# Reordering the tail of the output projection and the head of the routing phase: table-turning schedule, layer-norm pipelining, and which engine makes the first query-weight remainders

A Trainium2 kernel in raw Bass, reviewed for correctness before it was run.

## The reference

~~~python
import jax
import jax.numpy as jnp
from jax import lax
import numpy as np
D_MODEL = 2048
BATCH = 1
SEQ = 512
DEPTH = 1
SB_HEADS = 16
SB_HEAD_DIM = 64
SB_WIDTH = SB_HEADS * SB_HEAD_DIM
SB_BLOCK = 128
RWKV_HEADS = 16
RWKV_HEAD_DIM = 64
RWKV_WIDTH = RWKV_HEADS * RWKV_HEAD_DIM
DECAY_LORA = 64
ICLR_LORA = 64
GATE_LORA = 160
N_SHIFT_MIX = 6
GN_EPS = 64e-5
IN_COLS = 3 * SB_WIDTH + 4 * RWKV_WIDTH + 2 * D_MODEL
IN_SPLITS = (SB_WIDTH, 2 * SB_WIDTH, 3 * SB_WIDTH,
             3 * SB_WIDTH + RWKV_WIDTH, 3 * SB_WIDTH + 2 * RWKV_WIDTH,
             3 * SB_WIDTH + 3 * RWKV_WIDTH, 3 * SB_WIDTH + 4 * RWKV_WIDTH,
             3 * SB_WIDTH + 4 * RWKV_WIDTH + D_MODEL)
PEER_HEADS = 8
PEER_TOPK = 16
N_KEYS = 128
N_EXPERTS = N_KEYS * N_KEYS
PEER_KEY_DIM = 256
PEER_CHUNK = 128
PLE_DIM = 256
LN_EPS = 1e-5
DEEPNORM_ALPHA = (2 * DEPTH) ** 0.25
DEEPNORM_BETA = (8 * DEPTH) ** -0.25
kernel_name = 'hybrid_stickbreak_rwkv7_peer_block'
def _layer_norm(x, g, b):
    xf = x.astype(jnp.float32)
    mu = jnp.mean(xf, axis=-1, keepdims=True)
    var = jnp.mean(jnp.square(xf - mu), axis=-1, keepdims=True)
    return ((xf - mu) * lax.rsqrt(var + LN_EPS) * g + b).astype(x.dtype)
def _shift_lerp(z, mu):
    prev = jnp.pad(z, ((0, 0), (1, 0), (0, 0)))[:, :-1]
    return z + (prev - z) * mu
def _stick_breaking_attention(q, k, v):
    b, t, h, dh = q.shape
    n_blocks = t // SB_BLOCK
    scale = dh ** -0.5
    q_blocks = q.reshape(b, n_blocks, SB_BLOCK, h, dh).transpose(1, 0, 3, 2, 4)
    k_t = k.transpose(0, 2, 1, 3)
    v_t = v.transpose(0, 2, 1, 3)
    key_pos = jnp.arange(t)
    starts = jnp.arange(n_blocks) * SB_BLOCK
    def block(args):
        q_blk, start = args
        z = jnp.einsum('bhqd,bhkd->bhqk', q_blk, k_t).astype(jnp.float32) * scale
        q_pos = start + jnp.arange(SB_BLOCK)
        causal = key_pos[None, :] < q_pos[:, None]
        log_keep = jnp.where(causal, jax.nn.log_sigmoid(-z), 0.0)
        log_later = lax.cumsum(log_keep, axis=3, reverse=True) - log_keep
        w = jnp.where(causal, jnp.exp(jax.nn.log_sigmoid(z) + log_later), 0.0)
        return jnp.einsum('bhqk,bhkd->bhqd', w.astype(v_t.dtype), v_t)
    out = lax.map(block, (q_blocks, starts))
    return out.transpose(1, 0, 3, 2, 4).reshape(b, t, h * dh)
def _rwkv7_scan(r, log_w, k, v, a_vec, b_vec):
    bsz, _, h, n = r.shape
    def step(state, inp):
        r_t, lw_t, k_t, v_t, a_t, b_t = inp
        sa = jnp.einsum('bhvk,bhk->bhv', state, a_t)
        state = (state * jnp.exp(lw_t)[:, :, None, :]
                 + sa[..., None] * b_t[:, :, None, :]
                 + v_t[..., None] * k_t[:, :, None, :])
        return state, jnp.einsum('bhvk,bhk->bhv', state, r_t)
    xs = tuple(z.astype(jnp.float32).transpose(1, 0, 2, 3) for z in (r, log_w, k, v, a_vec, b_vec))
    _, y = lax.scan(step, jnp.zeros((bsz, h, n, n), jnp.float32), xs)
    return y.transpose(1, 0, 2, 3)
def _rwkv7_time_mix(r_in, k_in, v_in, c_in, mu, w0, w_lora1, w_lora2, a0, a_lora1, a_lora2,
                    g_lora1, g_lora2, k_k, k_a, r_k, lnx_w, lnx_b):
    bsz, t, _ = r_in.shape
    def heads(z):
        return z.reshape(bsz, t, RWKV_HEADS, RWKV_HEAD_DIM)
    r = _shift_lerp(r_in, mu[0])
    k = _shift_lerp(k_in, mu[1])
    v = _shift_lerp(v_in, mu[2])
    xw = _shift_lerp(c_in, mu[3])
    xa = _shift_lerp(c_in, mu[4])
    xg = _shift_lerp(c_in, mu[5])
    w = -jax.nn.softplus(-(w0 + jnp.tanh(xw @ w_lora1) @ w_lora2)) - 0.5
    log_decay = -jnp.exp(w.astype(jnp.float32))
    a = jax.nn.sigmoid(a0 + (xa @ a_lora1) @ a_lora2)
    g = jax.nn.sigmoid(xg @ g_lora1) @ g_lora2
    kk = heads(k * k_k).astype(jnp.float32)
    kk = kk / jnp.maximum(jnp.sqrt(jnp.sum(kk * kk, axis=-1, keepdims=True)), 1e-12)
    k = k * (1.0 + (a - 1.0) * k_a)
    rh, kh, vh, ah = heads(r), heads(k), heads(v), heads(a)
    y = _rwkv7_scan(rh, heads(log_decay), kh, vh, -kk, kk * ah)
    mean = jnp.mean(y, axis=-1, keepdims=True)
    var = jnp.mean(jnp.square(y - mean), axis=-1, keepdims=True)
    y = ((y - mean) * lax.rsqrt(var + GN_EPS)).reshape(bsz, t, RWKV_WIDTH) * lnx_w + lnx_b
    bonus = jnp.sum(rh * kh * r_k, axis=-1, keepdims=True) * vh
    y = y.astype(r_in.dtype) + bonus.reshape(bsz, t, RWKV_WIDTH)
    return y * g
def _peer_ffn(x, w_q, sub_keys, expert_u, expert_v):
    bsz, t, d = x.shape
    q = (x @ w_q).reshape(bsz, t, PEER_HEADS, 2, PEER_KEY_DIM // 2)
    s = jnp.einsum('bthcd,cnd->bthcn', q, sub_keys).astype(jnp.float32)
    top_s, top_i = lax.top_k(s, PEER_TOPK)
    cand_s = top_s[..., 0, :, None] + top_s[..., 1, None, :]
    cand_i = top_i[..., 0, :, None] * N_KEYS + top_i[..., 1, None, :]
    cand_s = cand_s.reshape(bsz, t, PEER_HEADS, PEER_TOPK * PEER_TOPK)
    cand_i = cand_i.reshape(bsz, t, PEER_HEADS, PEER_TOPK * PEER_TOPK)
    best_s, best_pos = lax.top_k(cand_s, PEER_TOPK)
    expert_idx = jnp.take_along_axis(cand_i, best_pos, axis=-1)
    gate = jax.nn.softmax(best_s, axis=-1)
    n_chunks = (bsz * t) // PEER_CHUNK
    n_sel = PEER_HEADS * PEER_TOPK
    xs = x.reshape(n_chunks, PEER_CHUNK, d)
    idx = expert_idx.reshape(n_chunks, PEER_CHUNK, n_sel)
    gs = gate.reshape(n_chunks, PEER_CHUNK, n_sel).astype(x.dtype)
    def chunk(args):
        xc, ic, gc = args
        u = jnp.take(expert_u, ic, axis=0)
        act = jax.nn.gelu(jnp.einsum('cd,cjd->cj', xc, u), approximate=False) * gc
        return jnp.einsum('cj,cjd->cd', act, jnp.take(expert_v, ic, axis=0))
    return lax.map(chunk, (xs, idx, gs)).reshape(bsz, t, d)
def setup_inputs(seed: int = 0) -> dict:
    key = jax.random.key(seed)
    ks = jax.random.split(key, 32)
    f32 = jnp.float32
    L = DEPTH
    def nrm(k, shape, scale):
        return jax.random.normal(k, shape, f32) * scale
    return {
        'x': nrm(ks[0], (BATCH, SEQ, D_MODEL), 1.0),
        'p': nrm(ks[1], (DEPTH, BATCH, SEQ, PLE_DIM), 1.0),
        'w_in': nrm(ks[2], (L, D_MODEL, IN_COLS), D_MODEL ** -0.5),
        'rwkv_mu': jax.random.uniform(ks[3], (L, N_SHIFT_MIX, RWKV_WIDTH), f32),
        'rwkv_w0': jax.random.uniform(ks[4], (L, RWKV_WIDTH), f32, -2.0, 1.0),
        'rwkv_w_lora1': nrm(ks[5], (L, RWKV_WIDTH, DECAY_LORA), RWKV_WIDTH ** -0.5),
        'rwkv_w_lora2': nrm(ks[6], (L, DECAY_LORA, RWKV_WIDTH), 0.1 * DECAY_LORA ** -0.5),
        'rwkv_a0': nrm(ks[7], (L, RWKV_WIDTH), 0.1),
        'rwkv_a_lora1': nrm(ks[8], (L, RWKV_WIDTH, ICLR_LORA), RWKV_WIDTH ** -0.5),
        'rwkv_a_lora2': nrm(ks[9], (L, ICLR_LORA, RWKV_WIDTH), 0.5 * ICLR_LORA ** -0.5),
        'rwkv_g_lora1': nrm(ks[10], (L, RWKV_WIDTH, GATE_LORA), RWKV_WIDTH ** -0.5),
        'rwkv_g_lora2': nrm(ks[11], (L, GATE_LORA, RWKV_WIDTH), GATE_LORA ** -0.5),
        'rwkv_k_k': 0.85 + nrm(ks[12], (L, RWKV_WIDTH), 0.05),
        'rwkv_k_a': 1.0 + nrm(ks[13], (L, RWKV_WIDTH), 0.05),
        'rwkv_r_k': nrm(ks[14], (L, RWKV_HEADS, RWKV_HEAD_DIM), 0.1),
        'rwkv_lnx_w': 1.0 + nrm(ks[15], (L, RWKV_WIDTH), 0.02),
        'rwkv_lnx_b': nrm(ks[16], (L, RWKV_WIDTH), 0.02),
        'w_up_a': nrm(ks[17], (L, SB_WIDTH, D_MODEL), SB_WIDTH ** -0.5),
        'w_up_b': nrm(ks[18], (L, RWKV_WIDTH, D_MODEL), RWKV_WIDTH ** -0.5),
        'w_o': nrm(ks[19], (L, D_MODEL, D_MODEL), DEEPNORM_BETA * D_MODEL ** -0.5),
        'ln1_w': 1.0 + nrm(ks[20], (L, D_MODEL), 0.02),
        'ln1_b': nrm(ks[21], (L, D_MODEL), 0.02),
        'peer_w_q': nrm(ks[22], (L, D_MODEL, PEER_HEADS * PEER_KEY_DIM), D_MODEL ** -0.5),
        'peer_sub_keys': nrm(ks[23], (L, 2, N_KEYS, PEER_KEY_DIM // 2), (PEER_KEY_DIM // 2) ** -0.5),
        'peer_u': nrm(ks[24], (L, N_EXPERTS, D_MODEL), D_MODEL ** -0.5),
        'peer_v': nrm(ks[25], (L, N_EXPERTS, D_MODEL), DEEPNORM_BETA),
        'ple_w_gate': nrm(ks[26], (L, D_MODEL, D_MODEL), D_MODEL ** -0.5),
        'ple_w_proj': nrm(ks[27], (L, PLE_DIM, D_MODEL), DEEPNORM_BETA * PLE_DIM ** -0.5),
        'ln2_w': 1.0 + nrm(ks[28], (L, D_MODEL), 0.02),
        'ln2_b': nrm(ks[29], (L, D_MODEL), 0.02),
    }
def reference(x, p, w_in, rwkv_mu, rwkv_w0, rwkv_w_lora1, rwkv_w_lora2, rwkv_a0, rwkv_a_lora1,
              rwkv_a_lora2, rwkv_g_lora1, rwkv_g_lora2, rwkv_k_k, rwkv_k_a, rwkv_r_k, rwkv_lnx_w,
              rwkv_lnx_b, w_up_a, w_up_b, w_o, ln1_w, ln1_b, peer_w_q, peer_sub_keys, peer_u, peer_v,
              ple_w_gate, ple_w_proj, ln2_w, ln2_b):
    bsz, t, _ = x.shape
    for i in range(DEPTH):
        proj = x @ w_in[i]
        sb_q, sb_k, sb_v, rw_r, rw_k, rw_v, rw_c, gate_a, gate_b = jnp.split(proj, IN_SPLITS, axis=-1)
        y_a = _stick_breaking_attention(
            sb_q.reshape(bsz, t, SB_HEADS, SB_HEAD_DIM),
            sb_k.reshape(bsz, t, SB_HEADS, SB_HEAD_DIM),
            sb_v.reshape(bsz, t, SB_HEADS, SB_HEAD_DIM)) @ w_up_a[i]
        y_b = _rwkv7_time_mix(
            rw_r, rw_k, rw_v, rw_c, rwkv_mu[i], rwkv_w0[i], rwkv_w_lora1[i], rwkv_w_lora2[i],
            rwkv_a0[i], rwkv_a_lora1[i], rwkv_a_lora2[i], rwkv_g_lora1[i], rwkv_g_lora2[i],
            rwkv_k_k[i], rwkv_k_a[i], rwkv_r_k[i], rwkv_lnx_w[i], rwkv_lnx_b[i]) @ w_up_b[i]
        mixed = (jax.nn.sigmoid(gate_a) * y_a + jax.nn.sigmoid(gate_b) * y_b) @ w_o[i]
        x = _layer_norm(DEEPNORM_ALPHA * x + mixed, ln1_w[i], ln1_b[i])
        ffn = _peer_ffn(x, peer_w_q[i], peer_sub_keys[i], peer_u[i], peer_v[i])
        ple = jax.nn.sigmoid(x @ ple_w_gate[i]) * (p[i] @ ple_w_proj[i])
        x = _layer_norm(DEEPNORM_ALPHA * x + ffn + ple, ln2_w[i], ln2_b[i])
    return x
_drawn_inputs = setup_inputs
def setup_inputs(seed=0):
    import zlib
    import numpy as np
    out = dict(_drawn_inputs(seed))
    spreads = {}
    factors = {'rwkv_w_lora1': 4.77,
     'rwkv_w_lora2': 4.732,
     'rwkv_k_k': 4.881,
     'rwkv_lnx_w': 3.706,
     'rwkv_lnx_b': 4.149,
     'ln2_w': 2.735,
     'ln2_b': 2.851}
    for name, (base, spread) in spreads.items():
        noise = np.random.default_rng([zlib.crc32(name.encode()), seed]).standard_normal(out[name].shape)
        drawn = base * np.exp(spread * noise) if base else spread * noise
        out[name] = jnp.asarray(drawn.astype(out[name].dtype))
    for name, factor in factors.items():
        out[name] = (out[name] * factor).astype(out[name].dtype)
    return out
~~~

## The kernel before

This version passed the check below.

Parts that the change does not touch are left out, as marked.

~~~python
import itertools
import math
from contextlib import ExitStack
import concourse.bass as bass
from concourse import mybir
P = 128
T = 512
D = 2048
KT = D // P
NB = T // P
IN_COLS = 11264
F32 = mybir.dt.float32
F32R = mybir.dt.float32r
U32 = mybir.dt.uint32
ALU = mybir.AluOpType
ACT = mybir.ActivationFunctionType
AX = mybir.AxisListType.X
def semaphores(nc, ctx, prefix):
    made = []
    def sem(name):
        made.append(nc.alloc_semaphore(prefix + name))
        return made[-1]
# ... lines 23 to 67 left out
LATE = KT
IN_SCAN = 4
EARLY = IN_COLS // P - 2 * LATE
TURNED = EARLY + 16
MOVED_BESIDE_RWKV = 16
MOVED = 38
# ... lines 74 to 83 left out
def project_in(nc, x, w_in, proj_t, expert_u, turned_d, xt):
    GW = 256
    NQ = EARLY
    Q = 4
# ... lines 88 to 90 left out
    with ExitStack() as ctx:
        sem = semaphores(nc, ctx, "a_")
        def sb(name, shape, dt=F32):
            return ctx.enter_context(nc.sbuf_tensor("a_" + name, shape, dt))
# ... lines 95 to 101 left out
        ps = ctx.enter_context(nc.psum_tensor("a_ps", [P, 8, T], F32))
# ... lines 103 to 226 left out
class Late:
    KQ, Q = 4, KT // 4
# ... lines 229 to 278 left out
L = 64
NC = T // L
HD = 64
W = 1024
MB = W // P
H = W // HD
OFF_R = 3 * W
PARAMS = ["rwkv_w0", "rwkv_a0", "rwkv_k_k", "rwkv_k_a", "rwkv_r_k", "rwkv_lnx_w", "rwkv_lnx_b"]
DECAY = -math.exp(-0.5)
def rwkv_prepare(nc, proj_t, rwkv_mu, vecs, w_lora1, w_lora2, a_lora1, a_lora2, g_lora1, g_lora2,
# ... lines 289 to 291 left out
    with ExitStack() as ctx:
        def sb(name, shape, dt=F32):
            return ctx.enter_context(nc.sbuf_tensor("b_" + name, shape, dt))
# ... lines 295 to 329 left out
        ps = ctx.enter_context(nc.psum_tensor("b_ps", [P, 8, T], F32))
# ... lines 331 to 336 left out
        FIRST = 4
        AFTER = {"lora": 4, "gate": 2, "square": 2, "bonus": 2, "turned": 1}
        PER_HEADS = sum(AFTER.values()) - AFTER["lora"]
# ... lines 340 to 345 left out
        NV = 6 + len(PARAMS)
# ... lines 347 to 438 left out
        def _(pe):
# ... lines 440 to 445 left out
            for m in range(MB):
                pe.wait_ge(s["dve"], p1dve.at(m, "shift"))
                st, en = m == 0, m == MB - 1
                pe.matmul(ps[0:64, 0, :], w1[:, m, :], x3[:, m % 2, 0, :], start=st, stop=en)
# ... lines 450 to 468 left out
            for m in range(MB):
# ... lines 470 to 479 left out
                pieces(m, "square")
                pe.wait_ge(s["act"], ac_.at(m, "norm"))
                pe.wait_ge(s["dve"], dv_.at(m, "rk_part"))
                pe.matmul(ps[:, 3, :], ones[:, :], tmp[:, :], start=True, stop=True).then_inc(s["pe"], 1)
# ... lines 484 to 554 left out
        def _(dve):
# ... lines 556 to 579 left out
            for m in range(MB):
# ... lines 581 to 598 left out
                pieces(m, "square")
                dve.wait_ge(s["act"], ac_.at(m, "norm"))
                c.then("norm_max", dve.tensor_scalar(nrm[:, :], nrm[:, :], 1e-12, None, ALU.max))
                c.then("norm_inv", dve.reciprocal(nrm[:, :], nrm[:, :]))
# ... lines 603 to 663 left out
def rwkv_scan(nc, xg_d, gb_d, vk_d, decay_d, wt_d, y_d, proj_t, w_in, xt):
    R = 4
    with ExitStack() as ctx:
        def sb(name, shape, dt=F32):
            return ctx.enter_context(nc.sbuf_tensor("s_" + name, shape, dt))
# ... lines 669 to 677 left out
        ps = ctx.enter_context(nc.psum_tensor("s_ps", [P, 8, T], F32))
        MH = MB // 2
        X, S = (ps[:, n:n + 2, 0:T // 2].rearrange("p h (m j) -> p h m j", j=HD) for n in (0, 4))
        U = X
        late = Late(sb, sem, w_in, proj_t, xt, [ps[:, 2 + n, :] for n in range(2)], IN_COLS // P - IN_SCAN, IN_SCAN, 3, 4)
        assert late.pieces == 2 * NC
        AHEAD = 3
        Y = ps[:, 6, :].rearrange("p (m j) -> p m j", j=HD)
# ... lines 686 to 801 left out
        def _(dve):
            for e in range(2):
                dve.memset(vk[0][rows(e), e, 0, :, :], 0.0).then_inc(zeroed, 1)
            dve.wait_ge(const, 2)
            for u in range(R):
                for e in range(2):
# ... lines 808 to 828 left out
NPAIR = MB
EXP_LN_SET = 6
def attention_and_inverse(nc, proj_t, at_d, gx_d, wt_d, w_in, xt, expert_u, raw_d):
# ... lines 832 to 834 left out
    TOTAL = sum(width)
    BLOCKS = LATE - IN_SCAN
    PIECES = BLOCKS * Late.Q
    AFTER = {"sums0": 1, "sums1": 1, "scores0": 2, "scores1": 2}
    PER_PAIR = sum(AFTER.values())
    assert PER_PAIR * NPAIR == PIECES
    with ExitStack() as ctx:
        def sb(name, shape, dt=F32):
            return ctx.enter_context(nc.sbuf_tensor("d_" + name, shape, dt))
# ... lines 844 to 854 left out
        ps = ctx.enter_context(nc.psum_tensor("d_ps", [P, 8, T], F32))
        re = [sb(f"re{e}", [P, TOTAL]) for e in range(2)]
        late = Late(sb, sem, w_in, proj_t, xt, [ps[:, 6 + n, :] for n in range(2)], IN_COLS // P - LATE, BLOCKS, 2, 3)
        RR, WR, Q = late.RR, late.WR, late.Q
# ... lines 859 to 874 left out
        BESIDE = PIECES * 5 // 6
# ... lines 876 to 913 left out
        def _(pool):
# ... lines 915 to 921 left out
            def causal(tile, done):
                pool.affine_select(out=tile[:, :, 0:P], in_=tile[:, :, 0:P], compare_op=ALU.is_gt, fill=0.0,
                                   base=0, pattern=[[0, NB], [1, P]], channel_multiplier=-1).then_inc(done, 1)
            def first(p, e):
                if p >= 1:
                    pool.wait_ge(sum_done[e], p)
# ... lines 928 to 946 left out
        def _(pe):
# ... lines 948 to 970 left out
            def values(p, e):
# ... lines 972 to 977 left out
                mm.then_inc(out_done[e], 1)
            def pieces(first, count):
                for i in range(first, first + count):
                    late.multiply(pe, i)
            pe.wait_ge(const, 5)
            scores(0, 0)
            scores(0, 1)
# ... lines 985 to 997 left out
        def _(act):
            def scale(p):
                act.wait_ge(qkv_in[p % 2], 48 * (p // 2 + 1))
                act.activation(qs[p % 2][:, :], qkv[p % 2][:, 0, :], ACT.Copy, scale=HD ** -0.5).then_inc(scaled, 1)
            def first(p, e):
                act.wait_ge(v_turned[e], p + 1)
                act.wait_ge(z_done[e], p + 1)
# ... lines 1005 to 1014 left out
                act.wait_ge(abs_done[e], p + 1)
                act.activation(na[e][:, :], na[e][:, :], ACT.Exp, scale=-1.0).then_inc(exp_done[e], 1)
                act.wait_ge(exp_done[e], p + 1)
                act.activation(na[e][:, :], na[e][:, :], ACT.Ln, bias=1.0).then_inc(ln_done[e], 1)
# ... lines 1019 to 1025 left out
            def third(p, e):
# ... lines 1027 to 1030 left out
                act.copy(oc[p % 2][r, :], ps[r, 3 * e, :]).then_inc(copied[e], 1)
            def upper(first, end):
                for i in range(first, min(end, PIECES)):
                    late.upper(act, i)
# ... lines 1035 to 1056 left out
        def _(dve):
            def pieces(first, end):
                for i in range(first, end):
                    late.lower(dve, i)
# ... lines 1061 to 1064 left out
GN_EPS = 64e-5
LN_EPS = 1e-5
ALPHA = 2 ** 0.25
GATE_A, GATE_B = 7 * MB, 7 * MB + KT
def finish_and_mix(nc, y_d, cols_d, bonus_d, gate_d, proj_t, at_d, yb2, w_up_a, w_up_b, w_o, ctx_mixed, ctx_next):
    GB, GW, G = 2, 256, D // 256
    AHEAD, SLOTS, OPEN_B, BANKS, TURN_AT = 5, 8, 3, 6, 6
# ... lines 1072 to 1075 left out
    MERGED = units.index((1, 0))
    with ExitStack() as ctx_rows:
        y, sq, gate, bonus = (ctx_rows.enter_context(nc.sbuf_tensor("m_" + n, [P, MB, T], F32))
                              for n in ("y", "sq", "gate", "bonus"))
    mixed = [ctx_mixed.enter_context(nc.sbuf_tensor(f"mixed_{p}", [P, KT, T], F32R)) for p in ("hi", "lo")]
    at2 = [ctx_next.enter_context(nc.sbuf_tensor(f"m_at{p}", [P, MB, T], F32R)) for p in range(2)]
    next_w = [[z[:, MB // 2 * u:MB // 2 * (u + 1), :] for u in range(2)] for z in at2]
    raw_ring = [ctx_next.enter_context(nc.sbuf_tensor(f"m_raw{q}", [P, MB * GW], F32)) for q in range(3)]
# ... lines 1084 to 1087 left out
    with ExitStack() as ctx:
        def sb(name, shape, dt=F32):
            return ctx.enter_context(nc.sbuf_tensor("m_" + name, shape, dt))
# ... lines 1091 to 1098 left out
        ps = ctx.enter_context(nc.psum_tensor("m_ps", [P, 8, T], F32))
# ... lines 1100 to 1179 left out
        def _(pe):
            for v, (s, j) in enumerate(units):
                if v == TURN_AT:
                    pe.wait_ge(const, 2)
                    pe.wait_ge(norm_.sem, norm_.at(NB - 1, "norm"))
                    for m in range(MB):
                        if m >= 2:
# ... lines 1187 to 1194 left out
                for k in range(MB):
                    if j == 0:
                        pe.wait_ge(yb_lo if s else at_lo, k + 1)
                    mm = product(pe, ps[:, v % BANKS, :], [w[p][v % 3][:, k, :] for p in range(2)],
                                 [z[:, k, :] for z in (yb2 if s else at2)], k == 0, k == MB - 1)
                mm.then_inc(made, 1)
        def raw_of(eng, v):
            gi, b = divmod(v, GB)
            eng.wait_ge(raw_in[gi % 3], 16 * (gi // 3 + 1))
            if v >= 3:
                eng.wait_ge(made, v - 2)
            return raw[gi % 3][:, :, b * P:(b + 1) * P]
        def lo_part(eng, v):
# ... lines 1208 to 1216 left out
        A_DONE = units.index((0, KT - 1)) + 1
        def next_part(eng, part, q):
            gi = len(groups) + q
            eng.wait_ge(raw_in[gi % 3], 16 * (gi // 3 + 1))
            eng.wait_ge(made, A_DONE)
            if part == "lo":
                eng.wait_ge(next_hi, q + 1)
# ... lines 1224 to 1226 left out
        def _(act):
# ... lines 1228 to 1235 left out
            def square(n):
                act.wait_ge(centre_.sem, centre_.at(n, "centre"))
                act.activation(sq[:, n, :], y[:, n, :], ACT.Square).then_inc(squared, 1)
            def root(n):
# ... lines 1240 to 1260 left out
            for m in range(MB):
                act.wait_ge(turned, m + 1)
                act.activation(yb[:, m, :], ps[:, BANKS + m % 2, :], ACT.Identity, bias=col[:, 12, m:m + 1],
                               scale=col[:, 11, m:m + 1]).then_inc(scaled, 1)
                if m in (2, 5):
                    open_a(1 + m // 3)
# ... lines 1267 to 1295 left out
        def _(dve):
            def heads(t, n):
                return t[:, n, :].rearrange("p (h j) -> p h j", j=HD)
            def each(t, n):
                return t[:, n, :].unsqueeze(2).broadcast_to([P, H, HD])
            def centre(n):
                c = Turn(dve, centre_, n)
                dve.wait_ge(y_in[n], 16)
# ... lines 1304 to 1306 left out
            def spread(n):
# ... lines 1308 to 1310 left out
                c.mark("var", dve.tensor_scalar(var[:, n, :], var[:, n, :], 1.0 / HD, GN_EPS, ALU.mult, ALU.add))
            def norm(n):
                c = Turn(dve, norm_, n)
                dve.wait_ge(rooted, n + 1)
                c.then("inv", dve.reciprocal(var[:, n, :], var[:, n, :]))
                c.mark("norm", dve.tensor_tensor(heads(y, n), heads(y, n), each(var, n), ALU.mult))
            def gate_a(j):
                dve.wait_ge(made, units.index((0, j)) + 1)
                dve.wait_ge(ga_open, j + 1)
                dve.tensor_tensor(ga[:, j % SLOTS, :], ps[:, units.index((0, j)) % BANKS, :], ga[:, j % SLOTS, :],
                                  ALU.mult).then_inc(ga_gated, 1)
            def combine(v, j):
                dve.wait_ge(made, v + 1)
                dve.wait_ge(gb_open, j + 1)
                one, two = ga[:, j % SLOTS, :], gb[:, j % OPEN_B, :]
# ... lines 1326 to 1389 left out
class Norm:
    def __init__(self, nc, ctx, prefix, sem, early=False):
        self.rings = NB if early else 2
        self.early = early
        self.stats = [ctx.enter_context(nc.sbuf_tensor(f"{prefix}_stats{u}", [P, 4, 6], F32)) for u in range(self.rings)]
        self.mv = [ctx.enter_context(nc.sbuf_tensor(f"{prefix}_mv{u}", [P, 3], F32)) for u in range(self.rings)]
# ... lines 1396 to 1398 left out
        self.root, self.centred = sem("root"), sem("centred")
    def stats_of(self, dve, n, part, x):
        return dve.bn_stats(self.stats[n % self.rings][:, part, :], x[:, 512 * part:512 * (part + 1)])
    def moments(self, dve, n, x):
# ... lines 1403 to 1408 left out
        c.mark("eps", dve.tensor_scalar(mv[:, 1:2], mv[:, 1:2], LN_EPS, None, ALU.add))
    def inverse(self, dve, n):
        mv = self.mv[n % self.rings]
        c = Turn(dve, self.inverted, n)
        dve.wait_ge(self.root, n + 1)
        c.then("inv", dve.reciprocal(mv[:, 1:2], mv[:, 1:2]))
        c.mark("less", dve.scalar_tensor_tensor(mv[:, 2:3], mv[:, 0:1], -1.0, mv[:, 1:2], ALU.mult, ALU.mult))
    def scale(self, dve, n, x, gain, shift):
        c = Turn(dve, self.steps, n)
        dve.wait_ge(self.centred, n + 1)
        c.then("gain", dve.tensor_tensor(x, x, gain, ALU.mult))
        c.mark("shift", dve.tensor_tensor(x, x, shift, ALU.add))
    def vector(self, dve, n, x, gain, shift):
        self.moments(dve, n, x)
        self.inverse(dve, n)
        self.scale(dve, n, x, gain, shift)
    def take_root(self, act, n):
        mv = self.mv[n % self.rings]
        act.wait_ge(self.measured.sem, self.measured.at(n, "eps"))
        act.activation(mv[:, 1:2], mv[:, 1:2], ACT.Sqrt).then_inc(self.root, 1)
    def centre(self, act, n, x):
        mv = self.mv[n % self.rings]
        act.wait_ge(self.inverted.sem, self.inverted.at(n, "less"))
        act.activation(x, x, ACT.Identity, bias=mv[:, 2:3], scale=mv[:, 1:2]).then_inc(self.centred, 1)
    def scalar(self, act, n, x):
        self.take_root(act, n)
# ... lines 1435 to 1441 left out
def out_project(nc, mixed, w, raw, w_o, x, ln_w, ln_b, x1_d, expert_u, turned_d, query_raw, query_in, w_q):
    GW, G = 512, D // 512
    KQ = 4
    PIECES = G * (KT // KQ)
    with ExitStack() as ctx:
        def sb(name, shape, dt=F32):
            return ctx.enter_context(nc.sbuf_tensor("o_" + name, shape, dt))
# ... lines 1449 to 1455 left out
        ps = ctx.enter_context(nc.psum_tensor("o_ps", [P, 8, T], F32))
        const, x_in, ln_in, w_hi, w_lo = sem("const"), sem("x_in"), sem("ln_in"), sem("w_hi"), sem("w_lo")
        raw_in = [sem(f"raw_in{u}") for u in range(3)]
        made, added, turned, stored = sem("made"), sem("added"), sem("turned"), sem("stored")
        x2_hi, x2_lo = sem("x2_hi"), sem("x2_lo")
        u_in, u_turned, u_stored = [sem(f"u_in{r}") for r in range(2)], sem("u_turned"), sem("u_stored")
        block = ctx.enter_context(nc.Block())
        uv = turn_view(expert_u)
        wv = out_weights(w_o)
        @block.gpsimd
        def _(pool):
            Setup(pool, const).identity(ident)
        @block.sync
        def _(sp):
            def load_u(i):
                if i >= 2:
                    sp.wait_ge(u_turned, 4 * (i - 1))
                for a in range(4):
                    sp.dma_start(u_raw[i % 2][32 * a:32 * a + 32, :, :], uv[EARLY + i, a]).then_inc(u_in[i % 2], 16)
            def store_u(i):
                sp.wait_ge(u_turned, 4 * i + 4)
                sp.dma_start(turned_d[EARLY + i], u_turn[:, :, :]).then_inc(u_stored, 16)
            for q in range(3):
                sp.sem_inc(raw_in[q], 16)
            for q in range(PIECES):
                if q >= 3:
                    sp.wait_ge(w_lo, q - 2)
                    sp.dma_start(raw[q % 3], wv[q // KQ, q % KQ]).then_inc(raw_in[q % 3], 16)
                if q == 2:
                    sp.dma_start(res[:, :, :], x.rearrange("o (n p) d -> p (o n) d", p=P)).then_inc(x_in, 16)
                if q == 6:
                    sp.dma_start(gain[:, :], ln_w.partition_broadcast(P)).then_inc(ln_in, 16)
                    sp.dma_start(shift[:, :], ln_b.partition_broadcast(P)).then_inc(ln_in, 16)
                if q >= 3:
                    store_u(q - 3)
                if q >= 1:
                    load_u(q - 1)
            store_u(PIECES - 3)
            load_u(PIECES - 1)
            store_u(PIECES - 2)
            store_u(PIECES - 1)
            sp.dma_start(first_query(query_raw), query_weights(w_q)[0][:, :, 0:P]).then_inc(query_in, 16)
            for n in range(NB):
                sp.wait_ge(norm.steps.sem, norm.steps.at(n, "shift"))
                sp.dma_start(x1_d[n * P:(n + 1) * P, :], res[:, n, :]).then_inc(stored, 16)
            sp.wait_ge(stored, 16 * NB)
            sp.wait_ge(u_stored, 16 * PIECES)
        @block.tensor
        def _(pe):
            for q in range(PIECES):
                g, kq = divmod(q, KQ)
                pe.wait_ge(w_lo, q + 1)
                for n in range(NB):
                    j = NB * g + n
                    if kq == 0 and j >= 8:
                        pe.wait_ge(added, j - 7)
                    for k in range(KQ):
                        d = KQ * kq + k
                        mm = product(pe, ps[:, j % 8, :], [z[:, d, n * P:(n + 1) * P] for z in mixed],
                                     [w[p][q % 2][:, k, :] for p in range(2)], d == 0, d == KT - 1)
                    mm.then_inc(made, 1)
            pe.wait_ge(const, 2)
            pe.wait_ge(added, G * NB)
            for n in range(NB):
                pe.wait_ge(norm.steps.sem, norm.steps.at(n, "shift"))
                for k in range(0, KT, 4):
                    j = (n * KT + k) // 4
                    if j >= 8:
                        pe.wait_ge(x2_lo, j - 7)
                    for i in range(4):
                        t = pe.transpose(ps[:, j % 8, i * P:(i + 1) * P], res[:, n, (k + i) * P:(k + i + 1) * P],
                                         ident[:, :])
                    t.then_inc(turned, 1)
        def part_of(eng, part, q):
            eng.wait_ge(raw_in[q % 3], 16 * (q // 3 + 1))
            if q >= 2:
                eng.wait_ge(made, NB * (q - 1))
            if part == "lo":
                eng.wait_ge(w_hi, q + 1)
# ... lines 1535 to 1539 left out
        def _(act):
# ... lines 1541 to 1543 left out
            def keep(n):
                for k in range(0, KT, 4):
                    act.wait_ge(turned, (n * KT + k) // 4 + 1)
                    split(nc.scalar, nc.vector, "hi", *turned_of(n, k), x2_hi)
            for n in range(NB):
                norm.take_root(act, n)
            norm.centre(act, 0, res[:, 0, :])
            for n in range(NB):
                if n + 1 < NB:
                    norm.centre(act, n + 1, res[:, n + 1, :])
                keep(n)
        @block.vector
        def _(dve):
            dve.sem_inc(w_lo, 2)
            dve.wait_ge(x_in, 16)
            def add(g):
                for n in range(NB):
                    j = NB * g + n
                    c = slice(GW * g, GW * (g + 1))
                    dve.wait_ge(made, NB * ((g + 1) * KQ - 1) + n + 1)
                    dve.scalar_tensor_tensor(res[:, n, c], res[:, n, c], ALPHA, ps[:, j % 8, :],
                                             ALU.mult, ALU.add).then_inc(added, 1)
                if g < G - 1:
                    dve.wait_ge(added, NB * (g + 1))
                    for n in range(NB):
                        norm.stats_of(dve, n, g, res[:, n, :])
            def turn_u(i):
                dve.wait_ge(u_in[i % 2], 64 * (i // 2 + 1))
                if i >= 1:
                    dve.wait_ge(u_stored, 16 * i)
                for c in range(4):
                    turn(dve, u_turn[:, 4 * c:4 * c + 4, :], u_raw[i % 2], c).then_inc(u_turned, 1)
            for q in range(2, PIECES):
                part_of(dve, "lo", q)
                if q % KQ == 1:
                    add(q // KQ - 1)
                turn_u(q - 2)
            turn_u(PIECES - 2)
            turn_u(PIECES - 1)
            add(G - 1)
            dve.wait_ge(added, G * NB)
            dve.wait_ge(ln_in, 32)
            def keep_rest(n):
                for k in range(0, KT, 4):
                    dve.wait_ge(x2_hi, (n * KT + k) // 4 + 1)
                    split(nc.scalar, nc.vector, "lo", *turned_of(n, k), x2_lo)
            for n in range(NB):
                norm.moments(dve, n, res[:, n, :])
            for n in range(NB):
                norm.inverse(dve, n)
            for n in range(NB):
                norm.scale(dve, n, res[:, n, :], gain[:, :], shift[:, :])
                if n >= 1:
                    keep_rest(n - 1)
            keep_rest(NB - 1)
PH = 8
TOPK = 16
NKEY = 128
LEAST = -3.0e38
SEL = PH * TOPK
PD = 256
FOLD = 4
FEW = P // FOLD
FETCH = P + FEW
DENSE = T - FETCH
JOBS = SEL + SEL // FOLD
KEPT = 3
def route(nc, x2, w_q, sub_keys, p_in, w_gate, w_proj, x1_d, found, gates, fetch_idx, fetch_gates, base_d, xs_d,
          expert_u, raw_d, query_raw, query_in):
    GW = 256
    NJ = 2 * PH
    CW, CG, KQ, KP = 512, D // 512, 4, PD // P
    PIECE = KT // KQ + 1
    NR = CG * PIECE
    with ExitStack() as ctx:
        def sb(name, shape, dt=F32):
            return ctx.enter_context(nc.sbuf_tensor("f_" + name, shape, dt))
# ... lines 1621 to 1645 left out
        ps = ctx.enter_context(nc.psum_tensor("f_ps", [P, 8, T], F32))
# ... lines 1647 to 1669 left out
        def part_of(eng, part, j):
# ... lines 1671 to 1674 left out
                eng.wait_ge(raw_in[u], 16 * (j // 4 + 1))
            if j >= 2:
                eng.wait_ge(q_made, j - 1)
            if part == "lo":
                eng.wait_ge(w_hi, j + 1)
            here = first_query(query_raw) if j == 0 else raw[u][:, :, (j % 2) * P:(j % 2 + 1) * P]
            split(nc.scalar, nc.gpsimd, part, here, w[0][j % 2][:, :, :],
                  w[1][j % 2][:, :, :], w_hi if part == "hi" else w_lo)
        def depth(r):
            return KP if r % PIECE == PIECE - 1 else KQ
        def raw_piece(r):
            whole = raw[(r // 2) % 2][:, :, :].rearrange("p k c -> p (k c)").rearrange("p (h k c) -> p h k c", h=2, c=CW)
            return whole[:, r % 2, 0:depth(r), :]
        def w_piece(h, r):
            return w[h][r % 2][:, :, :].rearrange("p k c -> p (k c)").rearrange("p (k c) -> p k c", c=CW)[:, 0:depth(r), :]
        def piece_of(eng, part, r):
            eng.wait_ge(piece_in[r % 4], 16 * (r // 4 + 1))
            if r < 2:
                eng.wait_ge(q_made, NJ - 1 + r)
            else:
                g, kq = divmod(r - 2, PIECE)
# ... lines 1696 to 1704 left out
        @block.gpsimd
        def _(pool):
            c = Setup(pool, const)
            c.identity(ident)
            c.step(pool.iota(iota[:, :], pattern=[[1, TOPK]], base=0, channel_multiplier=0))
            assert c.n == 3
            for j in range(NJ):
                part_of(pool, "lo", j)
            def base(g):
                for n in range(NB):
                    pool.wait_ge(opened, g * NB + n + 1)
                    pool.wait_ge(pj_kept, g * NB + n + 1)
                    pool.tensor_tensor(pj[n][:, :], sg[n][:, :], pj[n][:, :], ALU.mult).then_inc(multiplied, 1)
# ... lines 1718 to 1725 left out
        def _(sp):
            for g in range(NJ // 2):
# ... lines 1728 to 1731 left out
                if g == 0:
                    sp.dma_start(keys[:, :, :], sub_keys.rearrange("o c n d -> n (o c) d")).then_inc(keys_in, 16)
                    sp.dma_start(pin, p_in.rearrange("o q (n p) d -> p (o q n) d", p=P)).then_inc(p_in_done, 16)
                for h in range(2):
                    move_u(sp, expert_u, raw_d, 2 * MOVED + 2 * g + h, u_moved)
# ... lines 1737 to 1750 left out
            for r in range(NR):
                if r < 4:
                    sp.wait_ge(w_lo, NJ - 2 + 2 * (r // 2))
                else:
                    sp.wait_ge(g_lo, r - 3)
# ... lines 1756 to 1770 left out
            sp.wait_ge(xs_stored, 16 * 32)
            sp.wait_ge(u_moved, 64 * 2 * (NKEY - TURNED - MOVED))
            for n in range(NB):
                sp.wait_ge(base_stored[n], 16 * CG)
        @block.tensor
        def _(pe):
            pe.wait_ge(const, 2)
            pe.wait_ge(keys_in, 16)
            for c in range(2):
                t = pe.transpose(ps[:, 7, c * P:(c + 1) * P], keys[:, c, :], ident[:, :])
            t.then_inc(keys_turned, 1)
            pe.wait_ge(p_in_done, 16)
            for k in range(KP):
                for n in range(NB):
                    t = pe.transpose(ps[:, 4 + k, n * P:(n + 1) * P], pin[:, n, k * P:(k + 1) * P], ident[:, :])
                t.then_inc(p_turned, 1)
            def scores(j):
                pe.wait_ge(q_kept, j + 1)
                if j == 0:
                    pe.wait_ge(keys_kept, 1)
                    pe.wait_ge(pt_lo, KP)
                if j >= 4:
                    pe.wait_ge(s_kept, j - 3)
# ... lines 1794 to 1797 left out
            for j in range(NJ):
                pe.wait_ge(w_lo, j + 1)
                if j >= 4:
                    pe.wait_ge(q_kept, j - 3)
                for k in range(KT):
                    mm = product(pe, ps[:, j % 4, :], [w[p][j % 2][:, k, :] for p in range(2)],
                                 [x2[p][:, k, :] for p in range(2)], k == 0, k == KT - 1)
                mm.then_inc(q_made, 1)
                if j >= 1:
                    scores(j - 1)
            scores(NJ - 1)
            pe.wait_ge(q_kept, NJ)
            for r in range(NR):
                g, kq = divmod(r, PIECE)
                pe.wait_ge(g_lo, r + 1)
                for n in range(NB):
# ... lines 1814 to 1816 left out
                    if kq == PIECE - 1:
                        if g == 0:
                            pe.wait_ge(s_kept, NJ - 3 + n)
                        else:
                            pe.wait_ge(pj_kept, (g - 1) * NB + n + 1)
# ... lines 1822 to 1835 left out
        def _(act):
            part_of(act, "hi", 0)
            part_of(act, "hi", 1)
            act.wait_ge(keys_turned, 1)
            act.copy(keys_t[:, :, :].rearrange("p c n -> p (c n)"), ps[:, 7, 0:2 * P]).then_inc(keys_kept, 1)
            for k in range(KP):
                act.wait_ge(p_turned, k + 1)
                split(nc.scalar, nc.vector, "hi", ps[:, 4 + k, :], pt[0][:, k, :], pt[1][:, k, :], pt_hi)
            for j in range(NJ + 1):
# ... lines 1845 to 1859 left out
            def scale_x1(g):
                for n in range(NB):
                    act.wait_ge(x1c_in[n], 16 * (g + 1))
                    act.activation(x1c[n], x1c[n], ACT.Copy, scale=ALPHA).then_inc(x1_scaled, 1)
            def open_gates(g):
                for n in range(NB):
# ... lines 1866 to 1885 left out
                    keep_projection(g - 1)
                    scale_x1(g - 1)
            scale_x1(CG - 1)
            open_gates(CG - 1)
        @block.vector
        def _(dve):
            dve.wait_ge(const, 3)
            dve.tensor_copy(iota_f[:, :], iota[:, :]).then_inc(hd.sem, 1)
            for k in range(KP):
                dve.wait_ge(pt_hi, k + 1)
                split(nc.scalar, nc.vector, "lo", ps[:, 4 + k, :], pt[0][:, k, :], pt[1][:, k, :], pt_lo)
            def top16(c, which, keys_of, rest_of, out, out_i):
                def each(name, make, wait=True):
# ... lines 1899 to 1972 left out
def gate_matrix(nc, found, gates, gate_d, grid_last, last_stored, xs_d, xs):
    QUAD = 4
    NQ = P // QUAD
    SKIP = (FETCH - P) // QUAD
    UNITS = DENSE // QUAD
    RING = 4
    with ExitStack() as ctx:
        def sb(name, shape, dt=F32):
            return ctx.enter_context(nc.sbuf_tensor("g_" + name, shape, dt))
# ... lines 1982 to 1991 left out
        ps = ctx.enter_context(nc.psum_tensor("g_ps", [P, 8, T], F32))
# ... lines 1993 to 2006 left out
        def _(sp):
# ... lines 2008 to 2010 left out
            for n in range(NB - 2):
                sp.wait_ge(grid_kept, NQ * (n + 1) - SKIP)
                first = FETCH - P if n == 0 else 0
                t = P * (n + 1) - FETCH
                sp.dma_start(gv[:, :, t + first:t + P], grid[n % 2][:, :, first:P]).then_inc(grid_stored[n], 16)
            sp.wait_ge(xs_in, 32)
            for stored in grid_stored:
                sp.wait_ge(stored, 16)
        @block.tensor
        def _(pe):
            pe.wait_ge(const, 2)
            for n in range(NB - 1):
                for i, z in enumerate((found[0], found[1], gates)):
                    t = pe.transpose(ps[:, n, i * P:(i + 1) * P], z[:, n + 1, :], ident[:, :])
                t.then_inc(turned, 1)
            for u in range(UNITS):
# ... lines 2027 to 2031 left out
                for i in range(QUAD):
                    mm = pe.matmul(ps[:, 4 + u % RING, i * P:(i + 1) * P], left[u % RING][:, i, :],
                                   right[u % RING][:, i, :], start=True, stop=True)
                mm.then_inc(made, 1)
        @block.scalar
        def _(act):
            for n in range(NB - 1):
                act.wait_ge(turned, n + 1)
                act.copy(by_choice[n][:, :, :].rearrange("p c t -> p (c t)"), ps[:, n, 0:3 * P])
                act.activation(minus[n][:, :], ps[:, n, 0:P], ACT.Copy, scale=-1.0).then_inc(kept, 1)
            act.wait_ge(named, 1)
            act.wait_ge(kept, NB - 1)
            def ones_of(u):
# ... lines 2045 to 2051 left out
                if u >= RING:
                    act.wait_ge(made, u - RING + 1)
                act.activation(right[u % RING][:, :, :], apart[r % 2][:, :, :], ACT.Relu, bias=1.0, scale=-1.0)\
                   .then_inc(right_made, 1)
            ones_of(2)
            for u in range(UNITS):
                n, v = divmod(u + SKIP, NQ)
                if by_act(u + 3) and u + 3 < UNITS:
                    ones_of(u + 3)
                act.wait_ge(made, u + 1)
                if n >= 2 and v == 0:
                    act.wait_ge(grid_stored[n - 2], 16)
# ... lines 2064 to 2069 left out
        def _(dve):
            dve.wait_ge(const, 3)
            dve.tensor_copy(iota_f[:, :], iota[:, :]).then_inc(named, 1)
            dve.wait_ge(named, 1)
            for u in range(UNITS):
                n, v = divmod(u + SKIP, NQ)
                dve.wait_ge(kept, n + 1)
                if u >= RING:
                    dve.wait_ge(made, u - RING + 1)
                for i in range(QUAD):
                    t = v * QUAD + i
# ... lines 2081 to 2088 left out
def experts(nc, x1_d, xs, gate_d, grid_last, last_stored, fetch_idx, fetch_gates, expert_u, turned_d, raw_d, expert_v,
            yt, yt_last, y_fetch):
    STEPS = NKEY
    GRP, Q = 4, 4
    GROUPS = STEPS // GRP
    CH, ADDED = KT, KT - KEPT
    HB = 2
    YB = 8 - HB - KEPT
    AR, RR, UR, VR, WR = 7, 4, 3, 2, 3
    SLOTS = (1, 2, 3, 5, 6, 7, 9, 10, 11, 13)
    EARLY_STEPS, LATE_USES, SPLIT = 4, 22, DENSE - P
    with ExitStack() as ctx:
        def sb(name, shape, dt=F32, side="left"):
            return ctx.enter_context(nc.sbuf_tensor("h_" + name, shape, dt, side=side))
# ... lines 2103 to 2113 left out
        ps = ctx.enter_context(nc.psum_tensor("h_ps", [P, 8, T], F32))
# ... lines 2115 to 2154 left out
        def _(sp):
            def load_u(h):
                s = h // 2
                if h >= UR:
# ... lines 2159 to 2282 left out
        def _(dve):
            def turn_u(s, q):
                if not is_raw(s):
                    return
# ... lines 2287 to 2313 left out
            def add(y):
# ... lines 2315 to 2320 left out
                if y < CH:
                    dve.tensor_copy(out, made).then_inc(y_added, 1)
                else:
                    dve.tensor_tensor(out, out, made, ALU.add).then_inc(y_added, 1)
            def use_row(r):
                of_u, j = use(r)
# ... lines 2327 to 2387 left out
def finish(nc, yt, yt_last, y_first, y_few, base_d, ln_w, ln_b, out_d):
    with ExitStack() as ctx:
        def sb(name, shape, dt=F32):
            return ctx.enter_context(nc.sbuf_tensor("r_" + name, shape, dt))
# ... lines 2392 to 2397 left out
        ps = ctx.enter_context(nc.psum_tensor("r_ps", [P, 8, T], F32))
# ... lines 2399 to 2410 left out
        def _(sp):
            for n in range(NB):
                sp.dma_start(base[n][:, :], base_d[n * P:(n + 1) * P, :]).then_inc(base_in[n], 16)
                if n == 1:
                    sp.dma_start(gain[:, :], ln_w.partition_broadcast(P)).then_inc(ln_in, 16)
                    sp.dma_start(shift[:, :], ln_b.partition_broadcast(P)).then_inc(ln_in, 16)
            for n in range(NB):
                sp.wait_ge(norm.steps.sem, norm.steps.at(n, "shift"))
                sp.dma_start(out_d[0, n * P:(n + 1) * P, :], base[n][:, :]).then_inc(stored, 16)
            sp.wait_ge(stored, 16 * NB)
        @block.tensor
        def _(pe):
            pe.wait_ge(const, 3 + FOLD)
            for n in range(1, NB):
                for g in range(4):
# ... lines 2426 to 2447 left out
        def _(dve):
# ... lines 2449 to 2462 left out
            for n in range(NB):
                if n + 1 < NB:
                    measure(n + 1)
                if n == 0:
                    dve.wait_ge(ln_in, 32)
                norm.scale(dve, n, base[n][:, :], gain[:, :], shift[:, :])
                if n + 1 < NB:
                    norm.inverse(dve, n + 1)
def build(nc, a, out):
    def dram(name, shape):
        return nc.dram_tensor(name, shape, F32, kind="Internal").ap()
# ... lines 2474 to 2486 left out
    xt = [ctx_x.enter_context(nc.sbuf_tensor(f"xt_{p}", [P, KT, T], F32R)) for p in ("hi", "lo")]
# ... lines 2488 to 2494 left out
    with ExitStack() as ctx:
        widths = (("first", SEL), ("few", SEL // FOLD))
        fetch_idx = [ctx.enter_context(nc.sbuf_tensor(f"idx_{n}", [P, c], U32)) for n, c in widths]
        fetch_gates = [ctx.enter_context(nc.sbuf_tensor(f"gates_{n}", [P, c], F32)) for n, c in widths]
        with ExitStack() as ctx_choice:
            found = [ctx_choice.enter_context(nc.sbuf_tensor(f"found{i}", [P, NB, SEL], F32)) for i in range(2)]
            gates = ctx_choice.enter_context(nc.sbuf_tensor("gates", [P, NB, SEL], F32))
            with ExitStack() as ctx_mixed:
                ctx_next = ExitStack()
                with ExitStack() as ctx_yb:
                    yb2 = [ctx_yb.enter_context(nc.sbuf_tensor(f"yb_{p}", [P, MB, T], F32R, side="right"))
# ... lines 2506 to 2508 left out
                query_raw = ctx_mixed.enter_context(nc.sbuf_tensor("query_raw", [P, 4, D // 4], F32, side="right"))
# ... lines 2510 to 2517 left out
            xs = [ctx.enter_context(nc.sbuf_tensor(f"xs{p}", [P, KT, DENSE], F32R, side="right")) for p in range(2)]
            with nc.sbuf_tensor("grid_last", [P, NKEY, P], F32, side="right") as grid_last:
                gate_matrix(nc, found, gates, sums_d, grid_last, last_stored, xs_d, xs)
        yt = ctx.enter_context(nc.sbuf_tensor("yt", [P, KT - KEPT, DENSE], F32))
        yt_last = [ctx.enter_context(nc.sbuf_tensor(f"yt_last{i}", [P, DENSE], F32)) for i in range(KEPT)]
        y_fetch = [ctx.enter_context(nc.sbuf_tensor(f"y_{n}", [P, D], F32, side="right")) for n, _ in widths]
# ... lines 2524 to 2526 left out
INPUTS = ["x", "p", "w_in", "rwkv_mu", "rwkv_w0", "rwkv_w_lora1", "rwkv_w_lora2", "rwkv_a0", "rwkv_a_lora1",
# ... lines 2528 to 2530 left out
def kernel(**inputs):
# ... lines 2532 to 2536 left out
    for name in INPUTS:
        arrays[f"in_{name}"] = np.ascontiguousarray(inputs[name])
        a[name] = nc.dram_tensor(f"in_{name}", arrays[f"in_{name}"].shape, F32, kind="ExternalInput").ap()
    out = nc.dram_tensor("out", (1, T, D), F32, kind="ExternalOutput").ap()
# ... lines 2541 to 2543 left out
~~~

## The change

The change shortens two phase boundaries. In `out_project` the sixteen expert-table turns are packed into the weight loop by `turns_at`, and the last residual add, moments, root, inverse and centring are pipelined per token block, so the layer norm starts earlier. In `route` the vector engine, idle at that point, makes the low parts of the first two query weight blocks. The key and `p` transposes move behind the first query product, so the tensor engine can start on that product sooner.

~~~diff
--- before.py
+++ after.py
@@ -1461,8 +1461,14 @@
         u_in, u_turned, u_stored = [sem(f"u_in{r}") for r in range(2)], sem("u_turned"), sem("u_stored")
         block = ctx.enter_context(nc.Block())
         uv = turn_view(expert_u)
         wv = out_weights(w_o)
+        FIRST_TURN, DOUBLE = 2, (4, 7)
+        def turns_at(q):
+            if q < FIRST_TURN:
+                return range(0)
+            first = q - FIRST_TURN + sum(d < q for d in DOUBLE)
+            return range(first, first + (2 if q in DOUBLE else 1))
         @block.gpsimd
         def _(pool):
             Setup(pool, const).identity(ident)
         @block.sync
@@ -1485,15 +1491,15 @@
                     sp.dma_start(res[:, :, :], x.rearrange("o (n p) d -> p (o n) d", p=P)).then_inc(x_in, 16)
                 if q == 6:
                     sp.dma_start(gain[:, :], ln_w.partition_broadcast(P)).then_inc(ln_in, 16)
                     sp.dma_start(shift[:, :], ln_b.partition_broadcast(P)).then_inc(ln_in, 16)
-                if q >= 3:
-                    store_u(q - 3)
-                if q >= 1:
-                    load_u(q - 1)
-            store_u(PIECES - 3)
-            load_u(PIECES - 1)
-            store_u(PIECES - 2)
+                if q == 0:
+                    load_u(0)
+                    load_u(1)
+                for i in turns_at(q - 1):
+                    store_u(i)
+                    if i + 2 < PIECES:
+                        load_u(i + 2)
             store_u(PIECES - 1)
             sp.dma_start(first_query(query_raw), query_weights(w_q)[0][:, :, 0:P]).then_inc(query_in, 16)
             for n in range(NB):
                 sp.wait_ge(norm.steps.sem, norm.steps.at(n, "shift"))
@@ -1514,10 +1520,12 @@
                         mm = product(pe, ps[:, j % 8, :], [z[:, d, n * P:(n + 1) * P] for z in mixed],
                                      [w[p][q % 2][:, k, :] for p in range(2)], d == 0, d == KT - 1)
                     mm.then_inc(made, 1)
             pe.wait_ge(const, 2)
-            pe.wait_ge(added, G * NB)
+            pe.wait_ge(added, (G - 1) * NB)
             for n in range(NB):
+                if n == 1:
+                    pe.wait_ge(added, G * NB)
                 pe.wait_ge(norm.steps.sem, norm.steps.at(n, "shift"))
                 for k in range(0, KT, 4):
                     j = (n * KT + k) // 4
                     if j >= 8:
@@ -1546,28 +1554,29 @@
                     act.wait_ge(turned, (n * KT + k) // 4 + 1)
                     split(nc.scalar, nc.vector, "hi", *turned_of(n, k), x2_hi)
             for n in range(NB):
                 norm.take_root(act, n)
-            norm.centre(act, 0, res[:, 0, :])
+                if n >= 1:
+                    norm.centre(act, n - 1, res[:, n - 1, :])
+            norm.centre(act, NB - 1, res[:, NB - 1, :])
             for n in range(NB):
-                if n + 1 < NB:
-                    norm.centre(act, n + 1, res[:, n + 1, :])
                 keep(n)
         @block.vector
         def _(dve):
             dve.sem_inc(w_lo, 2)
             dve.wait_ge(x_in, 16)
+            def add_block(g, n):
+                j = NB * g + n
+                c = slice(GW * g, GW * (g + 1))
+                dve.wait_ge(made, NB * ((g + 1) * KQ - 1) + n + 1)
+                dve.scalar_tensor_tensor(res[:, n, c], res[:, n, c], ALPHA, ps[:, j % 8, :],
+                                         ALU.mult, ALU.add).then_inc(added, 1)
             def add(g):
                 for n in range(NB):
-                    j = NB * g + n
-                    c = slice(GW * g, GW * (g + 1))
-                    dve.wait_ge(made, NB * ((g + 1) * KQ - 1) + n + 1)
-                    dve.scalar_tensor_tensor(res[:, n, c], res[:, n, c], ALPHA, ps[:, j % 8, :],
-                                             ALU.mult, ALU.add).then_inc(added, 1)
-                if g < G - 1:
-                    dve.wait_ge(added, NB * (g + 1))
-                    for n in range(NB):
-                        norm.stats_of(dve, n, g, res[:, n, :])
+                    add_block(g, n)
+                dve.wait_ge(added, NB * (g + 1))
+                for n in range(NB):
+                    norm.stats_of(dve, n, g, res[:, n, :])
             def turn_u(i):
                 dve.wait_ge(u_in[i % 2], 64 * (i // 2 + 1))
                 if i >= 1:
                     dve.wait_ge(u_stored, 16 * i)
@@ -1576,26 +1585,29 @@
             for q in range(2, PIECES):
                 part_of(dve, "lo", q)
                 if q % KQ == 1:
                     add(q // KQ - 1)
-                turn_u(q - 2)
-            turn_u(PIECES - 2)
-            turn_u(PIECES - 1)
-            add(G - 1)
-            dve.wait_ge(added, G * NB)
-            dve.wait_ge(ln_in, 32)
+                for i in turns_at(q):
+                    turn_u(i)
             def keep_rest(n):
                 for k in range(0, KT, 4):
                     dve.wait_ge(x2_hi, (n * KT + k) // 4 + 1)
                     split(nc.scalar, nc.vector, "lo", *turned_of(n, k), x2_lo)
+            def scale(n):
+                if n == 0:
+                    dve.wait_ge(ln_in, 32)
+                norm.scale(dve, n, res[:, n, :], gain[:, :], shift[:, :])
             for n in range(NB):
+                add_block(G - 1, n)
+                dve.wait_ge(added, (G - 1) * NB + n + 1)
                 norm.moments(dve, n, res[:, n, :])
-            for n in range(NB):
-                norm.inverse(dve, n)
-            for n in range(NB):
-                norm.scale(dve, n, res[:, n, :], gain[:, :], shift[:, :])
                 if n >= 1:
-                    keep_rest(n - 1)
+                    norm.inverse(dve, n - 1)
+            norm.inverse(dve, NB - 1)
+            scale(0)
+            for n in range(1, NB):
+                scale(n)
+                keep_rest(n - 1)
             keep_rest(NB - 1)
 PH = 8
 TOPK = 16
 NKEY = 128
@@ -1677,9 +1689,9 @@
                 eng.wait_ge(q_made, j - 1)
             if part == "lo":
                 eng.wait_ge(w_hi, j + 1)
             here = first_query(query_raw) if j == 0 else raw[u][:, :, (j % 2) * P:(j % 2 + 1) * P]
-            split(nc.scalar, nc.gpsimd, part, here, w[0][j % 2][:, :, :],
+            split(nc.scalar, nc.vector if j < 2 else nc.gpsimd, part, here, w[0][j % 2][:, :, :],
                   w[1][j % 2][:, :, :], w_hi if part == "hi" else w_lo)
         def depth(r):
             return KP if r % PIECE == PIECE - 1 else KQ
         def raw_piece(r):
@@ -1707,9 +1719,9 @@
             c = Setup(pool, const)
             c.identity(ident)
             c.step(pool.iota(iota[:, :], pattern=[[1, TOPK]], base=0, channel_multiplier=0))
             assert c.n == 3
-            for j in range(NJ):
+            for j in range(2, NJ):
                 part_of(pool, "lo", j)
             def base(g):
                 for n in range(NB):
                     pool.wait_ge(opened, g * NB + n + 1)
@@ -1773,18 +1785,19 @@
             for n in range(NB):
                 sp.wait_ge(base_stored[n], 16 * CG)
         @block.tensor
         def _(pe):
-            pe.wait_ge(const, 2)
-            pe.wait_ge(keys_in, 16)
-            for c in range(2):
-                t = pe.transpose(ps[:, 7, c * P:(c + 1) * P], keys[:, c, :], ident[:, :])
-            t.then_inc(keys_turned, 1)
-            pe.wait_ge(p_in_done, 16)
-            for k in range(KP):
-                for n in range(NB):
-                    t = pe.transpose(ps[:, 4 + k, n * P:(n + 1) * P], pin[:, n, k * P:(k + 1) * P], ident[:, :])
-                t.then_inc(p_turned, 1)
+            def turn_inputs():
+                pe.wait_ge(const, 2)
+                pe.wait_ge(keys_in, 16)
+                for c in range(2):
+                    t = pe.transpose(ps[:, 7, c * P:(c + 1) * P], keys[:, c, :], ident[:, :])
+                t.then_inc(keys_turned, 1)
+                pe.wait_ge(p_in_done, 16)
+                for k in range(KP):
+                    for n in range(NB):
+                        t = pe.transpose(ps[:, 4 + k, n * P:(n + 1) * P], pin[:, n, k * P:(k + 1) * P], ident[:, :])
+                    t.then_inc(p_turned, 1)
             def scores(j):
                 pe.wait_ge(q_kept, j + 1)
                 if j == 0:
                     pe.wait_ge(keys_kept, 1)
@@ -1802,9 +1815,11 @@
                 for k in range(KT):
                     mm = product(pe, ps[:, j % 4, :], [w[p][j % 2][:, k, :] for p in range(2)],
                                  [x2[p][:, k, :] for p in range(2)], k == 0, k == KT - 1)
                 mm.then_inc(q_made, 1)
-                if j >= 1:
+                if j == 0:
+                    turn_inputs()
+                else:
                     scores(j - 1)
             scores(NJ - 1)
             pe.wait_ge(q_kept, NJ)
             for r in range(NR):
@@ -1888,8 +1903,10 @@
             scale_x1(CG - 1)
             open_gates(CG - 1)
         @block.vector
         def _(dve):
+            for j in range(2):
+                part_of(dve, "lo", j)
             dve.wait_ge(const, 3)
             dve.tensor_copy(iota_f[:, :], iota[:, :]).then_inc(hd.sem, 1)
             for k in range(KP):
                 dve.wait_ge(pt_hi, k + 1)
~~~

## The check

The check is the build for the chip, then a run in the instruction-level simulator with its race detector on. The run must end, and the outputs must be finite and agree with the reference within bounds. The ways it can end:

A. it passes
B. a data race: two accesses to the same memory (SBUF, PSUM or DRAM) that nothing orders, a PSUM bank conflict among them
C. a semaphore race: a wait that different increments can meet, or an increment or clear that is not ordered with a wait and can change what the wait sees
D. deadlock or hang: instructions wait on each other for ever, whether the build finds the cycle, the simulator stops, or the run times out
E. NaN or inf turns up in an output or on the way
F. wrong values: finite, but they differ from the reference by more than the check allows
G. a read of memory that was never written or still holds another tile's data, or an access out of bounds
H. the build refuses the kernel: no space, an operand or instruction that the hardware rules do not allow, or a check of the builder such as low-precision accumulation
I. the chip stops the program with an error

## The review, before the run

**Turn schedule (`out_project`).** `turns_at` gives q=2:{0}, 3:{1}, 4:{2,3}, 5:{4}, 6:{5}, 7:{6,7}, 8:{8}, and so on to 15:{15}. Every index 0..15 appears once. SP stores 0..14 through `turns_at(q - 1)`, then calls `store_u(PIECES - 1)`. Loads 0 and 1 come at q=0, and load i+2 follows store i.

The double at q=4 is the tight case. `turn_u(3)` waits for `u_stored` 48, so it needs store 2. SP issues that at q=5, after waiting for `w_lo` 3, which already holds, and for `u_turned` 12, which `turn_u(2)` gives. `u_raw` reuse is guarded by `u_turned >= 4*(i-1)`. No cycle.

**Layer-norm pipeline.** `add(g)` is now called only for g=0..2, and `add_block(G - 1, n)` covers the last group. The wait `added >= 12+n+1` precedes `moments(n)`.
- ACT runs root0, root1, centre0, root2, centre1, root3, centre2, centre3.
- DVE runs moments0, moments1, inverse0, moments2, inverse1, moments3, inverse2, inverse3. Each wait has its producer earlier in the other stream, so there is no deadlock.
- `centre(n)` and later `add_block(3, n')` touch different rows of `res`.

**PSUM in `out_project`.** Block 0's transposes use banks 0..3, last read by group 2 and covered by `added >= 12`. Banks 4..7 belong to group 3 and are covered by `added >= 16` at n=1. `steps` for block 0 also comes after every `add_block` on DVE. Safe.

**PSUM in `route`.** `turn_inputs` writes banks 4, 5 and 7, while product j uses banks 0..3. `scores(0)` runs after product 1 and waits for `keys_kept` and `pt_lo`. ACT's wait on `keys_turned` depends on product 0, which needs only hi 0 and DVE's lo 0. No cycle.

**`w_lo` in `route`: the least trusted place.** Before, Pool made every increment, so the value j+1 meant blocks 0..j were done. Now DVE increments for j=0 and j=1, and Pool for j=2..15, all on the same `w_lo`.

Consider what orders Pool's j=2 after DVE's j=1. `part_of(pool, "lo", 2)` waits for its raw weights, for `q_made >= j - 1 = 1`, and for `w_hi >= 3`.
- `q_made >= 1` needs product 0, which needs `w_lo >= 1`, DVE's first increment only.
- `w_hi >= 3` is ACT's hi 2. Its shown wait is again `q_made >= 1`, and ACT's visible work before it does not wait for DVE's lo 1.
- The group-1 raw load fills the second raw buffer and should need no reuse wait.

No shown line makes Pool wait for DVE's second low part. After product 0, `w_lo` can reach 2 through DVE's j=1 or through Pool's j=2.

PE's `pe.wait_ge(w_lo, j + 1)` at j=1 waits for 2. If Pool's increment met it, product 1 would read `w[1][1]` before DVE had written it. SP's reuse wait on the first raw buffer presumably counts the same semaphore and would be equally ambiguous.

In ordinary timing DVE finishes long before Pool, so values would come out right. A detector judging by ordering should still object. The Trainium skill's "Trainium Architecture — The Big Picture" says engines run in parallel and synchronise only through semaphores, so DVE's earlier issue does not order Pool. From j=3 on, Pool waits for `q_made >= 2`, which closes the gap. The trouble is confined to values 2 and 3.

A separate semaphore for DVE's two blocks, or a Pool wait for `w_lo >= 2` before block 2, would settle it.

**Numerics and legality.** The subtraction is the same on either engine, and `split` already takes `nc.vector` elsewhere. No new buffers are allocated.

Chances: A 14%, B 7%, C 72%, D 2%, E 1%, F 1%, G 1%, H 1%, I 1%.
Forecast: C

## The result

The version failed with a semaphore race.

~~~text
SemaphoreRace: Pool (I-11376) increments semaphore 106:f_w_lo from 2 to 3 and is not ordered after SP (I-11604)'s wait for it >= 2, which can be met by DVE (I-14030) (incremented it to 2) and also by this update: on hardware the wait may pass after either.
~~~

## The repair

A later version passed the same check. Against the failing version:

~~~diff
--- before.py
+++ after.py
@@ -1714,18 +1714,19 @@
             if part == "lo":
                 eng.wait_ge(g_hi, r + 1)
             split(nc.scalar, nc.gpsimd, part, raw_piece(r), w_piece(0, r), w_piece(1, r), g_hi if part == "hi" else g_lo)
         @block.gpsimd
         def _(pool):
             c = Setup(pool, const)
             c.identity(ident)
             c.step(pool.iota(iota[:, :], pattern=[[1, TOPK]], base=0, channel_multiplier=0))
             assert c.n == 3
+            pool.wait_ge(w_lo, 2)
             for j in range(2, NJ):
                 part_of(pool, "lo", j)
             def base(g):
                 for n in range(NB):
                     pool.wait_ge(opened, g * NB + n + 1)
                     pool.wait_ge(pj_kept, g * NB + n + 1)
                     pool.tensor_tensor(pj[n][:, :], sg[n][:, :], pj[n][:, :], ALU.mult).then_inc(multiplied, 1)
                     pool.wait_ge(multiplied, g * NB + n + 1)
                     pool.wait_ge(x1_scaled, g * NB + n + 1)
~~~

## Why

**The fault.** The change split the producer of one counting semaphore between two engines. Before it, `for j in range(NJ): part_of(pool, "lo", j)` made every increment of `w_lo` from Pool, in program order, so a value of k meant that low parts 0 to k-1 were done. The lines that break this are:

- `split(nc.scalar, nc.vector if j < 2 else nc.gpsimd, part, here, ...)`
- `for j in range(2, NJ):` in Pool
- `for j in range(2): part_of(dve, "lo", j)` in DVE

All of them still count on the same `w_lo`. A value of 2 now means either "DVE 0 and DVE 1" or "DVE 0 and Pool 2".

**Why nothing orders the two.** Pool's block 2 waits for its raw load, for `q_made >= 1` and for `w_hi >= 3`. Product 0 gives `q_made` 1 and needs only `w_lo >= 1`, which is DVE's first increment. ACT's third high part is likewise not shown to wait for DVE's second low part. So Pool may increment while DVE's block 1 is unfinished.

**The message.** In the run the order was the harmless one: DVE incremented to 2, then Pool went from 2 to 3. The counts match this: two DVE increments come first, so Pool's step from 2 to 3 is its j=2. The detector judges by ordering. It found an SP wait for `>= 2` that DVE met, and Pool's increment, by the message not ordered after that wait and by the shown lines not after DVE's increment, could have met it too.

The shown SP wait `sp.wait_ge(w_lo, NJ - 2 + 2 * (r // 2))` asks for 14 or 16. The wait for 2 is therefore among the left-out lines, most likely the reuse guard of the raw buffers in the `g` loop. PE's `pe.wait_ge(w_lo, j + 1)` at j=1 has the same threshold and the same ambiguity. Whether the tool would have reported it next is not run.

**The repair.** Its single new line is `pool.wait_ge(w_lo, 2)` before Pool's loop. Pool then makes no increment until the value is 2, and only DVE's two increments can bring it there. Every wait for 1 or 2 is met by DVE alone. Every higher value is reached by Pool alone, in program order. The old meaning of the counter is back for SP and PE alike.

This is a cure, not a silencing: it adds the missing order between DVE's second block and Pool's first. It makes no cycle, because for j=0 and 1 `part_of` skips the `q_made` wait, and DVE runs these two before `dve.wait_ge(const, 3)`. They need raw data and ACT's first two high parts, nothing from Pool's loop.

The repair touches nothing else. `turns_at`, the pipelined layer norm in `out_project`, the reordered ACT roots and centres, and `turn_inputs` all stand as they were in the failing version. The repaired version passed with them, so none of them had to be undone. Nor does the move of the two blocks to DVE need undoing.

A separate semaphore for DVE's two blocks would also remove the ambiguity, at the cost of changing each wait; not run.

**Not settled.** The exact SP line is not shown, nor is ACT's loop body. No run shows the bad order actually happening.

## On a chip

It could do harm: if DVE were late, `w_lo` would reach 2 through Pool's block 2, PE could read `w[1][1]` before DVE had finished it, and SP could pass its own wait for 2 too early. This rests on the code, on the tool's words "on hardware the wait may pass after either", and on the Trainium skill's "Trainium Architecture — The Big Picture", by which engines are ordered only through semaphores. By the shown waits DVE starts well ahead, so the bad order looks improbable; no chip run and no timing is shown.

## The review in hindsight

The forecast was right, and the deciding step was asking what a value of `w_lo` means once two engines increment it, ending in "No shown line makes Pool wait for DVE's second low part." The review worked the case on PE's wait for 2 and mentioned SP's only as presumed; the tool named SP's wait, with the same cause. Its second proposal, "a Pool wait for `w_lo >= 2` before block 2", is the repair that was made.

One step does not hold: "From j=3 on, Pool waits for `q_made >= 2`, which closes the gap." `q_made` 2 comes from product 1, which starts on `w_lo >= 2`, the very wait that DVE 0 and Pool 2 can meet together. So `q_made >= 2` does not show that DVE's block 1 is done, and "confined to values 2 and 3" was not proved. A firm order shown in code comes later: `scores(0)` waits for `pt_lo`, which DVE raises only after both blocks, and product 2 follows `scores(0)`. Pool's block 4 waits for `q_made >= 3`, which is product 2, so the stated limit to values 2 and 3 does hold, though not for the reason given. The forecast does not depend on this step.

## What to carry to other kernels

When work that increments one counting semaphore is divided between engines, check for every wait whether its threshold can be reached by more than one set of increments. Where it can, make that wait definite, for instance by ordering the second engine's first increment after the first engine's last one with a wait for that count, or by giving the second engine a semaphore of its own. Do not use an ambiguous wait as a link in the proof that a later increment is ordered. A run in which the increments fall in the intended order is no evidence: here they did, and the detector still objected.
